# A change to a kernel

A Trainium2 kernel in Tile. Each change is traced through the code before it is run; then its result is given, and at the end why.

## The inputs

From the reference program:

~~~python
D_MODEL = 1024
BATCH = 1
SEQ = 1024
DEPTH = 1
DEC_BATCH = 8
DEC_SEQ = 8
PAST_LEN = 8192
PAGE_SIZE = 128
MIX_WIDTH = D_MODEL
A_GROUPS = 4
A_WIDTH = MIX_WIDTH // 2
A_CH = A_WIDTH // A_GROUPS
CHUNK = 128
R_HEADS = 4
R_WIDTH = MIX_WIDTH - A_WIDTH
R_DK = R_WIDTH // R_HEADS
R_DV = R_WIDTH // R_HEADS
RET_CHUNK = 128
ROPE_BASE = 10000.0
IN_WIDTH = 2 * A_WIDTH + 4 * R_WIDTH
N_MEM = 256
CA_HEADS = 4
CA_DH = D_MODEL // CA_HEADS
PEER_HEADS = 8
PEER_KEYS = 128
PEER_EXPERTS = PEER_KEYS * PEER_KEYS
PEER_TOPK = 16
PEER_DKEY = 256
PEER_DHALF = PEER_DKEY // 2
PEER_BLOCK = 128
ALPHA = (2 * DEPTH) ** 0.25
BETA = (8 * DEPTH) ** -0.25
LN_EPS = 1e-5
kernel_name = 'hybrid_gmlp_retention_peer_step'
_first_inputs = setup_inputs
_narrow_inputs = setup_inputs
~~~

The reference program's inputs, by name, type and shape:

~~~text
x_prompt: float32 [1, 1024, 1024]
x_sample: float32 [8, 8, 1024]
mem_prompt: float32 [1, 256, 1024]
cache_mem_k: float32 [1, 8, 256, 4, 256]
cache_mem_v: float32 [1, 8, 256, 4, 256]
state_ret: float32 [1, 8, 4, 128, 128]
w_in: float32 [1, 1024, 3072]
w_s: float32 [1, 4, 128, 128]
b_s: float32 [1, 4, 128]
gate_ln_g: float32 [1, 4, 128]
gate_ln_b: float32 [1, 4, 128]
ret_gn_g: float32 [1, 4, 128]
ret_gn_b: float32 [1, 4, 128]
w_o: float32 [1, 1024, 1024]
ln1_g: float32 [1, 1024]
ln1_b: float32 [1, 1024]
ca_wq: float32 [1, 1024, 1024]
ca_wk: float32 [1, 1024, 1024]
ca_wv: float32 [1, 1024, 1024]
ca_wo: float32 [1, 1024, 1024]
ln2_g: float32 [1, 1024]
ln2_b: float32 [1, 1024]
peer_wq: float32 [1, 1024, 2048]
peer_subkeys: float32 [1, 8, 2, 128, 128]
peer_u: float32 [1, 16384, 1024]
peer_v: float32 [1, 16384, 1024]
ln3_g: float32 [1, 1024]
ln3_b: float32 [1, 1024]
~~~

## The kernel

This version passes the check below. Parts that the changes do not touch are left out, as marked.

~~~python
from contextlib import ExitStack
import numpy as np
import concourse.bass as bass
import concourse.tile as tile
from concourse import mybir
from concourse._compat import with_exitstack
F32 = mybir.dt.float32
I32 = mybir.dt.int32
U32 = mybir.dt.uint32
AF = mybir.ActivationFunctionType
ALU = mybir.AluOpType
AX = mybir.AxisListType
D = 1024
NT = 8
SMP = 8
KB = 8
QK = 2
ALPHA = 2.0 ** 0.25
EPS = 1e-5
GAM = [1.0 - 2.0 ** (-5.0 - h) for h in range(4)]
BATCHES = [[0], [1, 2], [3, 4], [5, 6], [7, 8]]
NWB = 6
NG = 6
LAG = 4
NFL = 4
NEG = -3.0e38
def rows(t):
    return 64 if t == SMP else 128
C_OFF = {}
def _consts():
    f = np.float32
    i = np.arange(128, dtype=np.float64)
    cols = []
    off = [0]
    def put(name, a):
        a = np.asarray(a, np.float64).astype(f)
        full = np.zeros((128, int(np.prod(a.shape[1:]))), f)
        full[: a.shape[0]] = a.reshape(a.shape[0], -1)
        C_OFF[name] = (off[0], full.shape[1])
        off[0] += full.shape[1]
        cols.append(full)
    put("ident", np.eye(128))
    inv = (f(1.0) / (f(10000.0) ** (np.arange(64, dtype=f) / f(64)))).astype(f)
    pos = np.zeros((9, 128), f)
    for t in range(8):
        pos[t] = np.arange(128) + 128 * t
    pos[8] = 8192 + np.arange(128) % 8
    ang = (pos[:, :, None] * inv[None, None, :]).astype(f)
    global ROT
    ROT = np.ascontiguousarray(np.stack([np.cos(ang), np.sin(ang)], 2).reshape(9, 128, 128).astype(f))
    g = np.array(GAM)
    s = i[:64] % 8
    bb = i[:64] // 8
    put("qd", np.stack([g[None] ** (i[:, None] + 1), np.pad(g[None] ** (s[:, None] + 1), ((0, 64), (0, 0)))], 1))
    put("kd", np.stack([g[None] ** (127 - i[:, None]), np.pad(g[None] ** (7 - s[:, None]), ((0, 64), (0, 0)))], 1))
    m = (i[None, :] >= i[:, None])[:, None, :] * g[None, :, None] ** (-(i[:, None, None] + 1))
    put("mask", m)
    ms = ((s[None, :] >= s[:, None]) & (bb[None, :] == bb[:, None]))[:, None, :] * g[None, :, None] ** (-(s[:, None, None] + 1))
    put("mask_s", ms)
    put("tri", (i[None, :] >= i[:, None]) * 1.0)
    put("tri_s", ((s[None, :] >= s[:, None]) & (bb[None, :] == bb[:, None])) * 1.0)
    put("bm", (bb[:, None] == np.arange(8)[None]) * 1.0)
    put("i16", np.tile(np.arange(16.0)[None], (128, 1)))
    return np.concatenate(cols, 1)
CONST = _consts()
class Weights:
    def __init__(self, nc, pool, seq, src):
        self.nc, self.pool, self.seq, self.src = nc, pool, seq, src
        self.tiles = {}
        self.loaded = 0
        self.done = 0
        self.load()
    def load(self):
        while self.loaded < len(self.seq) and self.loaded < self.done + NWB:
            name, c, q = self.seq[self.loaded]
            w = self.pool.tile([128, QK, 512], F32, name="w", tag="w", bufs=NWB)
            self.nc.sync.dma_start(w, self.src[name][c, q])
            self.tiles[self.loaded] = w
            self.loaded += 1
    def mm(self, i, p, lT, last):
        for k in range(KB):
            u = (KB // QK) * i + k // QK
            self.nc.tensor.matmul(p, lhsT=lT(k), rhs=self.tiles[u][:, k % QK, :], start=k == 0, stop=k == KB - 1)
            if last and k % QK == QK - 1:
                del self.tiles[u]
                self.done += 1
                self.load()
@with_exitstack
def body(ctx: ExitStack, tc: tile.TileContext, a):
    nc = tc.nc
    sb = ctx.enter_context(tc.tile_pool(name="sb", bufs=1))
    ps = ctx.enter_context(tc.tile_pool(name="ps", bufs=1, space=bass.MemoryType.PSUM))
    dr = ctx.enter_context(tc.tile_pool(name="dr", bufs=1, space=bass.MemoryType.DRAM))
    ctx.enter_context(tc.manual_schedule())
    def T(shape, tag, bufs=1, dt=F32):
        return sb.tile(shape, dt, name=tag, tag=tag, bufs=bufs)
    def MM():
        return ps.tile([128, 512], F32, name="mm", tag="mm", bufs=3)
    def SM():
        return ps.tile([128, 512], F32, name="sm", tag="sm", bufs=3)
    def bc(ap1d, n, P=128):
        return bass.AP(tensor=ap1d.tensor, offset=ap1d.offset, ap=[[0, P], [1, n]])
    cst = T([128, CONST.shape[1]], "cst")
    nc.scalar.dma_start(cst, a["const"])
    def C(name, P=128):
        o, n = C_OFF[name]
        return cst[:P, o:o + n]
    ident = C("ident")
    i16 = C("i16")
    qdv = C("qd").rearrange("p (t h) -> p t h", t=2)
    kdv = C("kd").rearrange("p (t h) -> p t h", t=2)
    maskv = C("mask").rearrange("p (h i) -> p h i", h=4)
    maskv_s = C("mask_s").rearrange("p (h i) -> p h i", h=4)
    seq = []
    plan = []
    for bi, batch in enumerate(BATCHES):
        for name, n in (("w_in", 6), ("wk", 2), ("wv", 2), ("w_o", 2), ("wq", 2), ("wo", 2), ("pq", 4)):
            if name in ("wk", "wv") and bi:
# ... lines 119 to 129 left out
    S = T([128, 4, 128], "S")
    gl = T([128, 4, 512], "gl")
    diag = None
    mhalf = T([128, 1], "mhalf")
    nc.vector.memset(mhalf, -0.5)
    def load_small():
        nc.scalar.dma_start(wsT, a["wsT"])
        nc.scalar.dma_start(wsS, a["wsS"])
        nc.scalar.dma_start(bsT, a["bsT"])
        nc.scalar.dma_start(bsS, a["bsS"])
        for j, n in enumerate(("gate_ln_g", "gate_ln_b", "ret_gn_g", "ret_gn_b")):
            nc.scalar.dma_start(gl[:, j, :], bc(a[n], 512))
        nc.vector.tensor_tensor(wsT, wsT, C("tri").unsqueeze(1).to_broadcast([128, 4, 128]), op=ALU.mult)
        nc.vector.tensor_tensor(wsS, wsS, C("tri_s", 64).unsqueeze(1).to_broadcast([64, 4, 64]), op=ALU.mult)
        nc.vector.memset(S, 0.0)
    done = {}
    st = {}
    def stats(src, P, n, tag):
        b = T([128, 2, 6], "bn_" + tag, 2)
        w = min(n, 512)
        for j in range(n // w):
            nc.vector.bn_stats(b[:P, j, :], src[:, j * w:(j + 1) * w])
        mv = T([128, 4], "mv_" + tag, 3)
        nc.vector.bn_aggr(mv[:P, 0:2], b[:P, :n // w, :].rearrange("p a b -> p (a b)"))
        nc.vector.tensor_scalar(mv[:P, 2:3], mv[:P, 1:2], EPS, None, op0=ALU.add)
        nc.gpsimd.tensor_tensor(mv[:P, 2:3], mv[:P, 2:3], mhalf[:P], op=ALU.pow)
        nc.vector.scalar_tensor_tensor(mv[:P, 3:4], mv[:P, 0:1], -1.0, mv[:P, 2:3], op0=ALU.mult, op1=ALU.mult)
        return mv
    def norm(out, src, mv, P):
        nc.scalar.activation(out, src, AF.Identity, bias=mv[:P, 3:4], scale=mv[:P, 2:3])
    def transposes(src, P, n):
        p = SM()
        for j in range(n):
            nc.tensor.transpose(p[:, j * P:(j + 1) * P], src[:P, j * 128:(j + 1) * 128], ident[:P, :P])
        return p
    def post_gate(t, c, p):
        P = rows(t)
# ... lines 167 to 189 left out
    def post_ret(t, h, p):
        P = rows(t)
# ... lines 192 to 211 left out
        nc.scalar.activation(kd, k, AF.Copy, scale=kdv[:P, kind, h:h + 1])
        yield
        tp = SM()
        nc.tensor.transpose(tp[:, 0:P], q, ident[:P, :P])
        nc.tensor.transpose(tp[:, 128:128 + P], k, ident[:P, :P])
        qk = T([128, 2, 128], "g2", 3)
        nc.scalar.activation(qk[:, :, :P], tp[:, :256].rearrange("p (a b) -> p a b", a=2)[:, :, :P], AF.Copy)
        if smp:
            S8 = T([128, 8, 128], "ckv", 3)
            nc.sync.dma_start(S8, a["state"].rearrange("(b h) p e -> h p b e", h=4)[h])
            nc.vector.tensor_copy(st["dg"][:, h % 2, :].rearrange("p (b x) -> p b x", x=72)[:, :, 0:8],
                                  tp[:, :64].rearrange("p (b x) -> p b x", x=8))
            vm = T([128, 8, 128], "ckv", 3)
            nc.vector.tensor_tensor(vm[:64], v.unsqueeze(1).to_broadcast([64, 8, 128]),
                                    C("bm", 64).unsqueeze(2).to_broadcast([64, 8, 128]), op=ALU.mult)
        yield
        ip = SM()
        nc.tensor.matmul(ip[:P, :P], lhsT=qk[:, 1, :P], rhs=qk[:, 0, :P], start=True, stop=True)
        im = T([128, 128], "im", 2)
        nc.vector.tensor_mul(im[:P, :P], ip[:P, :P], (maskv_s if smp else maskv)[:P, h, :])
        yield
        op = SM()
        nc.tensor.matmul(op[:P, :128], lhsT=im[:P, :P], rhs=v, start=True, stop=False)
        if smp:
            for b in range(8):
                nc.tensor.matmul(op[:P, :128], lhsT=st["dg"][:, h % 2, b * 64:b * 64 + 64], rhs=S8[:, b, :],
                                 start=False, stop=b == 7)
            sn = T([128, 8, 128], "ckv", 3)
            for j in range(2):
                kv = SM()
                nc.tensor.matmul(kv, lhsT=kd, rhs=vm[:64, 4 * j:4 * j + 4, :].rearrange("p a b -> p (a b)"),
                                 start=True, stop=True)
                nc.vector.scalar_tensor_tensor(sn[:, 4 * j:4 * j + 4, :].rearrange("p a b -> p (a b)"),
                                               S8[:, 4 * j:4 * j + 4, :].rearrange("p a b -> p (a b)"), GAM[h] ** 8, kv,
                                               op0=ALU.mult, op1=ALU.add)
            nc.scalar.dma_start(a["rs_out"].rearrange("(b h) p e -> h p b e", h=4)[h], sn)
# ... lines 248 to 255 left out
        mv = stats(op[:P, :128], P, 128, "r")
        on = T([128, 128], "on", 2)
# ... lines 258 to 263 left out
    def to_aT(src, t, key):
        P = rows(t)
        aT = T([128, 8, 128], "aT", 3)
        st[key, t] = aT
        for j in range(2):
            p = transposes(src[:, j * 512:(j + 1) * 512], P, 4)
            dst = aT[:, 4 * j:4 * j + 4, :P]
            nc.scalar.activation(dst, p[:, :4 * P].rearrange("p (a b) -> p a b", a=4), AF.Copy)
    def post_cat(t):
        to_aT(st.pop(("cat", t)), t, "catT")
        yield
    def xslice(t):
        return a["xs"] if t == SMP else a["xp"][t * 128:(t + 1) * 128, :]
    def post_res(t, c, p, key, res, which):
        P = rows(t)
# ... lines 279 to 293 left out
        mv = stats(pre[:P], P, 1024, "l")
# ... lines 295 to 298 left out
        if key == "x2":
            x2 = dr.tile([P, 1024], F32, name=f"x2d{t}")
            nc.sync.dma_start(x2, pre[:P])
            done["x2", t] = x2
        else:
            st[key, t] = pre
        yield
        to_aT(pre[:P], t, key + "T")
        yield
    def load_ln(which):
        g = T([128, 2, 1024], "lng", 1)
        for j, n in enumerate("gb"):
            nc.sync.dma_start(g[:, j, :], bc(a[f"ln{which}_{n}"], 1024))
        st["ln", which] = g
    def softmax(sc, P):
# ... lines 314 to 325 left out
    def post_att(t, c, p):
        P = rows(t)
# ... lines 328 to 330 left out
        tp = transposes(qc[:P], P, 4)
# ... lines 332 to 340 left out
        tp = transposes(pr[:P], P, 4)
# ... lines 342 to 347 left out
        for d in range(4):
            for mb in range(2):
                nc.tensor.matmul(cp[:, d * 128:(d + 1) * 128],
                                 lhsT=memv[:, mb, c * 512 + d * 128:c * 512 + (d + 1) * 128],
                                 rhs=pT[:, (d // 2) * 2 + mb, :], start=mb == 0, stop=mb == 1)
        nc.scalar.activation(st["caT", t][:, 4 * c:4 * c + 4, :P], cp[:, :4 * P].rearrange("p (a b) -> p a b", a=4),
                             AF.Copy)
        yield
    def post_att_s(c, p):
        t = SMP
        dg = st["dg"]
        dgv = dg.rearrange("p d (b x) -> p d b x", x=72)[:, :, :, 0:8]
        qc = T([128, 512], "g1", 3)
        nc.scalar.activation(qc[:64], p[:64], AF.Copy, scale=1.0 / 16.0)
        if c == 0:
            st["caT", t] = T([128, 8, 128], "aT", 3)
        tp = transposes(qc[:64], 64, 4)
        qT = T([128, 4, 128], "g2", 3)
        nc.scalar.activation(qT[:, :, :64], tp[:, :256].rearrange("p (a b) -> p a b", a=4), AF.Copy)
        sc = SM()
        for h in range(2):
            nc.vector.tensor_copy(dgv, qT[:, 2 * h:2 * h + 2, :64].rearrange("p d (b x) -> p d b x", x=8))
            for b in range(8):
                kb = T([128, 2, 256], "ckv", 3)
                nc.sync.dma_start(kb, a["ckT"][b, 2 * c + h])
                for j in range(2):
                    nc.tensor.matmul(sc[:64, h * 256:(h + 1) * 256], lhsT=dg[:, j, b * 64:b * 64 + 64], rhs=kb[:, j, :],
                                     start=b == 0 and j == 0, stop=b == 7 and j == 1)
        pr = softmax(sc, 64)
        tp = transposes(pr[:64], 64, 4)
        pT = T([128, 4, 128], "g4", 2)
        nc.scalar.activation(pT[:, :, :64], tp[:, :256].rearrange("p (a b) -> p a b", a=4), AF.Copy)
        cp = SM()
        for h in range(2):
            nc.vector.tensor_copy(dgv, pT[:, 2 * h:2 * h + 2, :64].rearrange("p d (b x) -> p d b x", x=8))
            for b in range(8):
                vb = T([128, 2, 256], "ckv", 3)
                nc.sync.dma_start(vb, a["cv"][b].rearrange("(mb p) d -> p mb d", p=128)[:, :, c * 512 + h * 256:c * 512 + h * 256 + 256])
                for mb in range(2):
                    nc.tensor.matmul(cp[:64, h * 256:(h + 1) * 256], lhsT=dg[:, mb, b * 64:b * 64 + 64], rhs=vb[:, mb, :],
                                     start=b == 0 and mb == 0, stop=b == 7 and mb == 1)
        ca = T([128, 512], "g1", 3)
        nc.scalar.activation(ca[:64], cp[:64], AF.Copy)
        cp = transposes(ca[:64], 64, 4)
        nc.scalar.activation(st["caT", t][:, 4 * c:4 * c + 4, :64], cp[:, :256].rearrange("p (a b) -> p a b", a=4), AF.Copy)
        yield
    def post_peer(t, c, p, sub):
        P = rows(t)
        if c == 0:
            st["eid", t] = T([128, 128], "eid", 2)
            done["gw", t] = T([128, 128], "gw", NFL)
            done["ix", t] = T([128, 128], "ix", NFL, I32)
            done["ixT", t] = T([128, 128], "ixT", NFL, I32)
        q = T([128, 512], "g1", 3)
        nc.scalar.activation(q[:P], p[:P], AF.Copy)
        yield
        tp = transposes(q[:P], P, 4)
        qT = T([128, 4, 128], "g2", 3)
        nc.scalar.activation(qT[:, :, :P], tp[:, :4 * P].rearrange("p (a b) -> p a b", a=4), AF.Copy)
# ... lines 407 to 449 left out
        ij = T([128, 2, 2, 16], "ij", 2)
        siv = sif[:P].rearrange("p (h c) e -> p c h e", c=2)
        for w in range(2):
# ... lines 453 to 456 left out
            for j in range(2):
                nc.vector.tensor_tensor(oh[:P, j], oh[:P, j], siv[:, w, j, :].unsqueeze(1).to_broadcast([P, 16, 16]),
                                        op=ALU.mult)
            nc.vector.tensor_reduce(ij[:P, w], oh[:P], axis=AX.X, op=ALU.add)
        eid = st["eid", t]
        nc.vector.scalar_tensor_tensor(eid[:P, c * 32:(c + 1) * 32].rearrange("p (h e) -> p h e", h=2), ij[:P, 0], 128.0,
                                       ij[:P, 1], op0=ALU.mult, op1=ALU.add)
        nc.vector.tensor_copy(done["ix", t][:P, c * 32:(c + 1) * 32], eid[:P, c * 32:(c + 1) * 32])
        gw = done["gw", t]
        sm = T([128, 4], "smx", 2)
        nc.vector.tensor_scalar(sm[:P, 0:2], fv[:P, :, 0], -1.0, None, op0=ALU.mult)
        for j in range(2):
            nc.scalar.activation(gw[:P, c * 32 + j * 16:c * 32 + j * 16 + 16], fv[:P, j, :], AF.Exp, bias=sm[:P, j:j + 1],
                                 accum_out=sm[:P, 2 + j:3 + j])
        nc.vector.reciprocal(sm[:P, 2:4], sm[:P, 2:4])
        for j in range(2):
            nc.vector.tensor_scalar(gw[:P, c * 32 + j * 16:c * 32 + j * 16 + 16],
                                    gw[:P, c * 32 + j * 16:c * 32 + j * 16 + 16], sm[:P, 2 + j:3 + j], None, op0=ALU.mult)
        done["u", t, c] = True
        yield
        if c == 3:
            tp = SM()
            nc.tensor.transpose(tp[:, :P], eid[:P], ident[:P, :P])
            nc.vector.tensor_copy(done["ixT", t][:, :P], tp[:, :P])
            done["v", t] = True
        yield
    active = []
    def add(t, g):
        active.append((t, g))
        step_all()
    def step_all():
        for e in list(active):
            try:
                next(e[1])
            except StopIteration:
                active.remove(e)
    def drain(t):
        while any(e[0] == t for e in active):
            step_all()
    def post_mem(which, c, mb, p):
        mk = T([128, 512], "g1", 3)
        nc.scalar.activation(mk, p, AF.Copy)
        nc.scalar.dma_start(a["mk_out" if which == "wk" else "mv_out"][mb * 128:(mb + 1) * 128, c * 512:(c + 1) * 512], mk)
        if which == "wv":
            nc.vector.tensor_copy(memv[:, mb, c * 512:(c + 1) * 512], mk)
            yield
            return
        yield
        tp = transposes(mk, 128, 4)
        nc.vector.tensor_copy(memkT[:, 4 * c:4 * c + 4, mb * 128:(mb + 1) * 128], tp.rearrange("p (a b) -> p a b", a=4))
        yield
    W = Weights(nc, sb, seq, a)
    def front():
        memT = [T([128, 8, 128], "ckv", 3) for _ in range(2)]
        for i, (bi, name, c) in enumerate(plan):
            batch = BATCHES[bi]
            if name == "w_in" and c == 0:
                while fin[0] < batch[-1] + 1 - NFL:
                    yield None
                for t in batch:
                    P = rows(t)
                    aT = T([128, 8, 128], "aT", 3)
                    nc.sync.dma_start(aT[:, :, :P], a["xsT"] if t == SMP else a["xpT"][t])
                    st["xT", t] = aT
                    st["cat", t] = T([128, 1024], "nat", 4)
                    st["rot", t] = T([128, 128], "rot", 3)
                    nc.scalar.dma_start(st["rot", t], a["rot"][t])
                if bi == 0:
                    load_small()
                    for mb in range(2):
                        nc.sync.dma_start(memT[mb], a["memT"][mb])
                if SMP in batch:
                    st["dg"] = T([128, 2, 576], "dg")
                    nc.vector.memset(st["dg"], 0.0)
            if name == "pq":
                sub = T([128, 4, 128], "sub", 2)
                nc.sync.dma_start(sub, a["subT"][:, 4 * c:4 * c + 4, :])
            if name == "w_o" and c == 0:
                load_ln(1)
            if name == "wo" and c == 0:
                load_ln(2)
            if name in ("wk", "wv"):
                for mb in range(2):
                    p = MM()
                    W.mm(i, p, lambda k: memT[mb][:, k, :], mb == 1)
                    add("m", post_mem(name, c, mb, p))
                    yield 7.5
                continue
            if name == "wq" and c == 0:
                drain("m")
            for t in batch:
                P = rows(t)
# ... lines 549 to 569 left out
                yield 9.0
        while active:
            step_all()
            yield 3.0
    fin = [0]
    jobs = []
    for t in range(9):
        P = rows(t)
        for k in range(128):
            jobs.append(("u", t, k))
        for r in range(32):
            for c in range(P // 32):
                jobs.append(("v", t, c * 32 + r))
    lng3 = T([128, 2, 1024], "lng3")
    def gathers():
        for j, n in enumerate("gb"):
            nc.sync.dma_start(lng3[:, j, :], bc(a[f"ln3_{n}"], 1024))
        Z = T([128, 16, 64], "Z")
        nc.vector.memset(Z, 0.0)
        bufs = {}
        x2s = {}
        hd = {}
        comb = {}
        wT = {}
        def use(m):
            kind, t, i = jobs[m]
            P = rows(t)
            g = bufs.pop(m)
            if kind == "u":
                if i == 0:
                    hd[t] = T([128, 128], "hd", 1)
                nc.vector.tensor_tensor_reduce(out=g[:P], in0=g[:P], in1=x2s[t][:P], scale=1.0, scalar=0.0, op0=ALU.mult,
                                               op1=ALU.add, accum_out=hd[t][:P, i:i + 1])
                if i == 127:
                    nc.scalar.activation(hd[t][:P], hd[t][:P], AF.Gelu_apprx_tanh)
                    nc.vector.tensor_mul(hd[t][:P], hd[t][:P], done["gw", t][:P])
                    tp = SM()
                    nc.tensor.transpose(tp[:, :P], hd[t][:P], ident[:P, :P])
                    wT[t] = T([128, 128], "wT", 1)
                    nc.vector.tensor_copy(wT[t][:, :P], tp[:, :P])
            else:
                c, r = i // 32, i % 32
                if i == 0:
                    comb[t] = [ps.tile([128, 512], F32, name="cb", tag="cb", bufs=2) for _ in range(2)]
                z = (r % 4) * 4
                if c == 0:
                    nc.vector.tensor_copy(Z[:, z:z + P // 32, 31], wT[t][:, :P].rearrange("p (c r) -> p r c", r=32)[:, r, :])
                for n in range(2):
                    nc.tensor.matmul(comb[t][n][32 * c:32 * c + 32, :], lhsT=Z[:, z + c, 31 - r:63 - r], rhs=g[:, n * 512:(n + 1) * 512],
                                     start=r == 0, stop=r == 31, tile_position=(0, 32 * c))
                if i == P - 1:
                    fin[0] = t + 1
                    y = x2s.pop(t)
                    for n in range(2):
                        nc.vector.scalar_tensor_tensor(y[:P, n * 512:(n + 1) * 512], y[:P, n * 512:(n + 1) * 512], ALPHA,
                                                       comb[t][n][:P], op0=ALU.mult, op1=ALU.add)
                    mv = stats(y[:P], P, 1024, "y")
                    norm(y[:P], y[:P], mv, P)
                    nc.vector.tensor_mul(y[:P], y[:P], lng3[:P, 0, :])
                    nc.vector.tensor_add(y[:P], y[:P], lng3[:P, 1, :])
                    nc.scalar.dma_start(a["ys_out"] if t == SMP else a["yp_out"][t * 128:(t + 1) * 128, :], y[:P])
        for m in range(len(jobs) + LAG):
            if m < len(jobs):
                kind, t, i = jobs[m]
                P = rows(t)
                need = ("u", t, i // 32) if kind == "u" else ("v", t)
                while need not in done:
                    yield None
                if kind == "u" and i == 0:
                    x2s[t] = T([128, 1024], "x2g", 2)
                    nc.sync.dma_start(x2s[t][:P], done["x2", t])
                g = T([128, 1024], "gbuf", NG)
                bufs[m] = g
                if kind == "u":
                    nc.gpsimd.indirect_dma_start(out=g[:P], out_offset=None, in_=a["U"],
                                                 in_offset=bass.IndirectOffsetOnAxis(ap=done["ix", t][:P, i:i + 1], axis=0))
                else:
                    nc.gpsimd.indirect_dma_start(out=g, out_offset=None, in_=a["V"],
                                                 in_offset=bass.IndirectOffsetOnAxis(ap=done["ixT", t][:, i:i + 1], axis=0))
            if m >= LAG:
                use(m - LAG)
            yield 1.5
    clocks = {"f": 0.0, "g": 0.0}
    gens = {"f": front(), "g": gathers()}
    while gens:
        n = min(gens, key=lambda s: clocks[s])
        try:
            d = next(gens[n])
        except StopIteration:
            del gens[n]
# ... lines 660 to 664 left out
def _w(w, n):
    w = w.reshape(KB // QK, QK, 128, n, 512)
    return np.ascontiguousarray(w.transpose(3, 0, 2, 1, 4))
def kernel(**inp):
# ... lines 669 to 673 left out
    A = np.arange(1024).reshape(2, 4, 128)
    R = np.arange(1024, 3072).reshape(4, 4, 128)
    cols = np.concatenate([np.concatenate([A[0, 2 * c], A[0, 2 * c + 1], A[1, 2 * c], A[1, 2 * c + 1]]) for c in range(2)]
                          + [R[:, h].reshape(-1) for h in range(4)])
    ins = {
# ... lines 679 to 690 left out
        "wsS": np.tile(x["w_s"][0][:, :8, :8], (1, 8, 8)).transpose(2, 0, 1),
        "bsT": x["b_s"][0].T,
        "bsS": np.tile(x["b_s"][0][:, :8], (1, 8)).T,
        "subT": x["peer_subkeys"][0].reshape(16, 128, 128).transpose(2, 0, 1),
        "U": x["peer_u"][0],
        "V": x["peer_v"][0],
    }
    for n in ("gate_ln_g", "gate_ln_b", "ret_gn_g", "ret_gn_b", "ln1_g", "ln1_b", "ln2_g", "ln2_b", "ln3_g", "ln3_b"):
        ins[n] = x[n].reshape(-1)
    for n, s, k in (("w_o", "w_o", 2), ("wq", "ca_wq", 2), ("wk", "ca_wk", 2), ("wv", "ca_wv", 2), ("wo", "ca_wo", 2),
                    ("pq", "peer_wq", 4)):
# ... lines 702 to 706 left out
    for n, v in ins.items():
        v = np.ascontiguousarray(v)
        arrays[f"in_{n}_dram"] = v
        args[n] = nc.dram_tensor(f"in_{n}_dram", v.shape, mybir.dt.from_np(v.dtype), kind="ExternalInput").ap()
    for n, s in outs.items():
        args[n] = nc.dram_tensor(f"{n}_dram", s, F32, kind="ExternalOutput").ap()
# ... lines 713 to 720 left out
~~~

## The check

Each version is built for the chip and then run in the instruction-level simulator with its race detector on. The run must end, and the outputs must be finite and agree with the reference within bounds. A version can fail by a data race, a semaphore race, a deadlock, NaN or inf, wrong values, a read of memory that it has not written, or a refusal by the build. The simulator fills memory that was never written with NaN and refuses most reads of bytes that still belong to an earlier tile. Tile gives a tile its slot at its first write; tiles of one tag take their slots in the order in which the code first writes them, while other ready work may be reordered; a deadlock over slots is found when the kernel is built.

## Change 1, to the kernel above

~~~diff
--- before.py
+++ after.py
@@ -5,6 +5,7 @@
 from concourse import mybir
 from concourse._compat import with_exitstack
 F32 = mybir.dt.float32
+F32R = mybir.dt.float32r
 I32 = mybir.dt.int32
 U32 = mybir.dt.uint32
 AF = mybir.ActivationFunctionType
@@ -18,11 +19,15 @@
 ALPHA = 2.0 ** 0.25
 EPS = 1e-5
 GAM = [1.0 - 2.0 ** (-5.0 - h) for h in range(4)]
-BATCHES = [[0], [1, 2], [3, 4], [5, 6], [7, 8]]
+BATCHES = [[0], [1, 2], [3, 8], [4, 5], [6, 7]]
 NWB = 6
 NG = 6
 LAG = 4
-NFL = 4
+NFL = 5
+GT = [0, 1, 2, 3, 8]
+DT = [4, 5, 6, 7]
+FB = 2
+COST_G = 2.2
 NEG = -3.0e38
 def rows(t):
     return 64 if t == SMP else 128
@@ -60,6 +65,7 @@
     put("tri", (i[None, :] >= i[:, None]) * 1.0)
     put("tri_s", ((s[None, :] >= s[:, None]) & (bb[None, :] == bb[:, None])) * 1.0)
     put("bm", (bb[:, None] == np.arange(8)[None]) * 1.0)
+    put("iota", np.tile(np.arange(128.0)[None], (128, 1)))
     put("i16", np.tile(np.arange(16.0)[None], (128, 1)))
     return np.concatenate(cols, 1)
 CONST = _consts()
@@ -88,25 +94,33 @@
 @with_exitstack
 def body(ctx: ExitStack, tc: tile.TileContext, a):
     nc = tc.nc
-    sb = ctx.enter_context(tc.tile_pool(name="sb", bufs=1))
-    ps = ctx.enter_context(tc.tile_pool(name="ps", bufs=1, space=bass.MemoryType.PSUM))
+    pg = ctx.enter_context(tc.tile_pool(name="pg", bufs=1))
+    pc = ctx.enter_context(tc.tile_pool(name="pc", bufs=1, space=bass.MemoryType.PSUM))
     dr = ctx.enter_context(tc.tile_pool(name="dr", bufs=1, space=bass.MemoryType.DRAM))
     ctx.enter_context(tc.manual_schedule())
+    fctx = ExitStack()
+    sb = fctx.enter_context(tc.tile_pool(name="sb", bufs=1))
+    ps = fctx.enter_context(tc.tile_pool(name="ps", bufs=1, space=bass.MemoryType.PSUM))
     def T(shape, tag, bufs=1, dt=F32):
         return sb.tile(shape, dt, name=tag, tag=tag, bufs=bufs)
+    def TG(shape, tag, bufs=1, dt=F32):
+        return pg.tile(shape, dt, name=tag, tag=tag, bufs=bufs)
     def MM():
         return ps.tile([128, 512], F32, name="mm", tag="mm", bufs=3)
     def SM():
         return ps.tile([128, 512], F32, name="sm", tag="sm", bufs=3)
     def bc(ap1d, n, P=128):
         return bass.AP(tensor=ap1d.tensor, offset=ap1d.offset, ap=[[0, P], [1, n]])
-    cst = T([128, CONST.shape[1]], "cst")
+    cst = TG([128, CONST.shape[1]], "cst")
     nc.scalar.dma_start(cst, a["const"])
     def C(name, P=128):
         o, n = C_OFF[name]
         return cst[:P, o:o + n]
     ident = C("ident")
     i16 = C("i16")
+    iota = C("iota")
+    gsc = dr.tile([16, 128, 128, 32], F32, name="gsc")
+    x2Td = {t: dr.tile([128, 8, 128], F32, name=f"x2T{t}") for t in DT}
     qdv = C("qd").rearrange("p (t h) -> p t h", t=2)
     kdv = C("kd").rearrange("p (t h) -> p t h", t=2)
     maskv = C("mask").rearrange("p (h i) -> p h i", h=4)
@@ -130,7 +144,7 @@
     S = T([128, 4, 128], "S")
     gl = T([128, 4, 512], "gl")
     diag = None
-    mhalf = T([128, 1], "mhalf")
+    mhalf = TG([128, 1], "mhalf")
     nc.vector.memset(mhalf, -0.5)
     def load_small():
         nc.scalar.dma_start(wsT, a["wsT"])
@@ -145,11 +159,11 @@
     done = {}
     st = {}
     def stats(src, P, n, tag):
-        b = T([128, 2, 6], "bn_" + tag, 2)
+        b = TG([128, 2, 6], "bn_" + tag, 2)
         w = min(n, 512)
         for j in range(n // w):
             nc.vector.bn_stats(b[:P, j, :], src[:, j * w:(j + 1) * w])
-        mv = T([128, 4], "mv_" + tag, 3)
+        mv = TG([128, 4], "mv_" + tag, 3)
         nc.vector.bn_aggr(mv[:P, 0:2], b[:P, :n // w, :].rearrange("p a b -> p (a b)"))
         nc.vector.tensor_scalar(mv[:P, 2:3], mv[:P, 1:2], EPS, None, op0=ALU.add)
         nc.gpsimd.tensor_tensor(mv[:P, 2:3], mv[:P, 2:3], mhalf[:P], op=ALU.pow)
@@ -217,11 +231,13 @@
         qk = T([128, 2, 128], "g2", 3)
         nc.scalar.activation(qk[:, :, :P], tp[:, :256].rearrange("p (a b) -> p a b", a=2)[:, :, :P], AF.Copy)
         if smp:
-            S8 = T([128, 8, 128], "ckv", 3)
+            big = T([128, 4096], "big")
+            S8, vm, sn = (big[:, j * 1024:(j + 1) * 1024].rearrange("p (b e) -> p b e", b=8) for j in range(3))
+            dg = big[:, 3072:3648]
+            nc.vector.memset(dg, 0.0)
             nc.sync.dma_start(S8, a["state"].rearrange("(b h) p e -> h p b e", h=4)[h])
-            nc.vector.tensor_copy(st["dg"][:, h % 2, :].rearrange("p (b x) -> p b x", x=72)[:, :, 0:8],
+            nc.vector.tensor_copy(dg.rearrange("p (b x) -> p b x", x=72)[:, :, 0:8],
                                   tp[:, :64].rearrange("p (b x) -> p b x", x=8))
-            vm = T([128, 8, 128], "ckv", 3)
             nc.vector.tensor_tensor(vm[:64], v.unsqueeze(1).to_broadcast([64, 8, 128]),
                                     C("bm", 64).unsqueeze(2).to_broadcast([64, 8, 128]), op=ALU.mult)
         yield
@@ -234,9 +250,8 @@
         nc.tensor.matmul(op[:P, :128], lhsT=im[:P, :P], rhs=v, start=True, stop=False)
         if smp:
             for b in range(8):
-                nc.tensor.matmul(op[:P, :128], lhsT=st["dg"][:, h % 2, b * 64:b * 64 + 64], rhs=S8[:, b, :],
+                nc.tensor.matmul(op[:P, :128], lhsT=dg[:, b * 64:b * 64 + 64], rhs=S8[:, b, :],
                                  start=False, stop=b == 7)
-            sn = T([128, 8, 128], "ckv", 3)
             for j in range(2):
                 kv = SM()
                 nc.tensor.matmul(kv, lhsT=kd, rhs=vm[:64, 4 * j:4 * j + 4, :].rearrange("p a b -> p (a b)"),
@@ -304,6 +319,8 @@
             st[key, t] = pre
         yield
         to_aT(pre[:P], t, key + "T")
+        if key == "x2" and t in DT:
+            nc.sync.dma_start(x2Td[t], st["x2T", t])
         yield
     def load_ln(which):
         g = T([128, 2, 1024], "lng", 1)
@@ -355,7 +372,10 @@
         yield
     def post_att_s(c, p):
         t = SMP
-        dg = st["dg"]
+        big = T([128, 4096], "big")
+        ring = [big[:, j * 512:(j + 1) * 512].rearrange("p (a b) -> p a b", a=2) for j in range(5)]
+        dg = big[:, 2560:3712].rearrange("p (d x) -> p d x", d=2)
+        nc.vector.memset(dg, 0.0)
         dgv = dg.rearrange("p d (b x) -> p d b x", x=72)[:, :, :, 0:8]
         qc = T([128, 512], "g1", 3)
         nc.scalar.activation(qc[:64], p[:64], AF.Copy, scale=1.0 / 16.0)
@@ -368,7 +388,7 @@
         for h in range(2):
             nc.vector.tensor_copy(dgv, qT[:, 2 * h:2 * h + 2, :64].rearrange("p d (b x) -> p d b x", x=8))
             for b in range(8):
-                kb = T([128, 2, 256], "ckv", 3)
+                kb = ring[(8 * h + b) % 5]
                 nc.sync.dma_start(kb, a["ckT"][b, 2 * c + h])
                 for j in range(2):
                     nc.tensor.matmul(sc[:64, h * 256:(h + 1) * 256], lhsT=dg[:, j, b * 64:b * 64 + 64], rhs=kb[:, j, :],
@@ -381,7 +401,7 @@
         for h in range(2):
             nc.vector.tensor_copy(dgv, pT[:, 2 * h:2 * h + 2, :64].rearrange("p d (b x) -> p d b x", x=8))
             for b in range(8):
-                vb = T([128, 2, 256], "ckv", 3)
+                vb = ring[(16 + 8 * h + b) % 5]
                 nc.sync.dma_start(vb, a["cv"][b].rearrange("(mb p) d -> p mb d", p=128)[:, :, c * 512 + h * 256:c * 512 + h * 256 + 256])
                 for mb in range(2):
                     nc.tensor.matmul(cp[:64, h * 256:(h + 1) * 256], lhsT=dg[:, mb, b * 64:b * 64 + 64], rhs=vb[:, mb, :],
@@ -393,11 +413,15 @@
         yield
     def post_peer(t, c, p, sub):
         P = rows(t)
+        dn = t in DT
         if c == 0:
-            st["eid", t] = T([128, 128], "eid", 2)
-            done["gw", t] = T([128, 128], "gw", NFL)
-            done["ix", t] = T([128, 128], "ix", NFL, I32)
-            done["ixT", t] = T([128, 128], "ixT", NFL, I32)
+            st["eid", t] = T([128, 2, 128], "eid", 2)
+            if dn:
+                done["gw", t] = T([128, 128], "gwd", 2)
+            else:
+                done["gw", t] = TG([128, 128], "gw", NFL)
+                done["ix", t] = TG([128, 128], "ix", NFL, I32)
+                done["ixT", t] = TG([128, 128], "ixT", NFL, I32)
         q = T([128, 512], "g1", 3)
         nc.scalar.activation(q[:P], p[:P], AF.Copy)
         yield
@@ -459,9 +483,12 @@
                                         op=ALU.mult)
             nc.vector.tensor_reduce(ij[:P, w], oh[:P], axis=AX.X, op=ALU.add)
         eid = st["eid", t]
-        nc.vector.scalar_tensor_tensor(eid[:P, c * 32:(c + 1) * 32].rearrange("p (h e) -> p h e", h=2), ij[:P, 0], 128.0,
-                                       ij[:P, 1], op0=ALU.mult, op1=ALU.add)
-        nc.vector.tensor_copy(done["ix", t][:P, c * 32:(c + 1) * 32], eid[:P, c * 32:(c + 1) * 32])
+        if dn:
+            nc.vector.tensor_copy(eid[:, :, c * 32:(c + 1) * 32].rearrange("p c (h e) -> p c h e", h=2), ij)
+        else:
+            nc.vector.scalar_tensor_tensor(eid[:P, 0, c * 32:(c + 1) * 32].rearrange("p (h e) -> p h e", h=2), ij[:P, 0],
+                                           128.0, ij[:P, 1], op0=ALU.mult, op1=ALU.add)
+            nc.vector.tensor_copy(done["ix", t][:P, c * 32:(c + 1) * 32], eid[:P, 0, c * 32:(c + 1) * 32])
         gw = done["gw", t]
         sm = T([128, 4], "smx", 2)
         nc.vector.tensor_scalar(sm[:P, 0:2], fv[:P, :, 0], -1.0, None, op0=ALU.mult)
@@ -474,9 +501,33 @@
                                     gw[:P, c * 32 + j * 16:c * 32 + j * 16 + 16], sm[:P, 2 + j:3 + j], None, op0=ALU.mult)
         done["u", t, c] = True
         yield
-        if c == 3:
+        if c == 3 and dn:
             tp = SM()
-            nc.tensor.transpose(tp[:, :P], eid[:P], ident[:P, :P])
+            for j, src in enumerate((eid[:, 0, :], eid[:, 1, :], gw)):
+                nc.tensor.transpose(tp[:, j * 128:(j + 1) * 128], src, ident)
+            kt = T([128, 3, 128], "kt", 2)
+            nc.scalar.activation(kt, tp[:, :384].rearrange("p (a b) -> p a b", a=3), AF.Copy)
+            yield
+            n = DT.index(t)
+            for q in range(4):
+                gs = T([128, 128, 32], "big")
+                for tt in range(0, 32, 4):
+                    g4 = SM()
+                    for r in range(4):
+                        tok = q * 32 + tt + r
+                        oh = T([128, 2, 128], "ohd", 4)
+                        nc.vector.tensor_scalar(oh[:, 0, :], iota, kt[:, 1, tok:tok + 1], None, op0=ALU.is_equal)
+                        nc.vector.tensor_scalar(oh[:, 1, :], iota, kt[:, 0, tok:tok + 1], kt[:, 2, tok:tok + 1],
+                                                op0=ALU.is_equal, op1=ALU.mult)
+                        nc.tensor.matmul(g4[:, r * 128:(r + 1) * 128], lhsT=oh[:, 0, :], rhs=oh[:, 1, :], start=True,
+                                         stop=True)
+                    nc.scalar.activation(gs[:, :, tt:tt + 4].rearrange("p i t -> p t i"),
+                                         g4.rearrange("p (t i) -> p t i", t=4), AF.Copy)
+                    yield
+                nc.sync.dma_start(gsc[4 * n + q], gs)
+        elif c == 3:
+            tp = SM()
+            nc.tensor.transpose(tp[:, :P], eid[:P, 0, :], ident[:P, :P])
             nc.vector.tensor_copy(done["ixT", t][:, :P], tp[:, :P])
             done["v", t] = True
         yield
@@ -507,11 +558,11 @@
         yield
     W = Weights(nc, sb, seq, a)
     def front():
-        memT = [T([128, 8, 128], "ckv", 3) for _ in range(2)]
+        memT = T([128, 2, 8, 128], "big")
         for i, (bi, name, c) in enumerate(plan):
             batch = BATCHES[bi]
             if name == "w_in" and c == 0:
-                while fin[0] < batch[-1] + 1 - NFL:
+                while fin[0] + NFL < sum(1 for x in GT if x <= batch[-1]):
                     yield None
                 for t in batch:
                     P = rows(t)
@@ -523,11 +574,7 @@
                     nc.scalar.dma_start(st["rot", t], a["rot"][t])
                 if bi == 0:
                     load_small()
-                    for mb in range(2):
-                        nc.sync.dma_start(memT[mb], a["memT"][mb])
-                if SMP in batch:
-                    st["dg"] = T([128, 2, 576], "dg")
-                    nc.vector.memset(st["dg"], 0.0)
+                    nc.sync.dma_start(memT, a["memT"].rearrange("m p k t -> p m k t"))
             if name == "pq":
                 sub = T([128, 4, 128], "sub", 2)
                 nc.sync.dma_start(sub, a["subT"][:, 4 * c:4 * c + 4, :])
@@ -538,7 +585,7 @@
             if name in ("wk", "wv"):
                 for mb in range(2):
                     p = MM()
-                    W.mm(i, p, lambda k: memT[mb][:, k, :], mb == 1)
+                    W.mm(i, p, lambda k: memT[:, mb, k, :], mb == 1)
                     add("m", post_mem(name, c, mb, p))
                     yield 7.5
                 continue
@@ -573,61 +620,176 @@
             yield 3.0
     fin = [0]
     jobs = []
-    for t in range(9):
+    for t in GT:
         P = rows(t)
         for k in range(128):
             jobs.append(("u", t, k))
         for r in range(32):
             for c in range(P // 32):
                 jobs.append(("v", t, c * 32 + r))
-    lng3 = T([128, 2, 1024], "lng3")
+    def finish(y, t, lg, lb):
+        P = rows(t)
+        mv = stats(y[:P], P, 1024, "y")
+        norm(y[:P], y[:P], mv, P)
+        nc.vector.tensor_mul(y[:P], y[:P], lg[:P])
+        nc.vector.tensor_add(y[:P], y[:P], lb[:P])
+        nc.scalar.dma_start(a["ys_out"] if t == SMP else a["yp_out"][t * 128:(t + 1) * 128, :], y[:P])
+    def dense():
+        ctx2 = ctx.enter_context(ExitStack())
+        pd = ctx2.enter_context(tc.tile_pool(name="pd", bufs=1))
+        pp = ctx2.enter_context(tc.tile_pool(name="pp", bufs=1, space=bass.MemoryType.PSUM))
+        def TD(shape, tag, bufs=1, dt=F32):
+            return pd.tile(shape, dt, name=tag, tag=tag, bufs=bufs)
+        def split(hi, lo, raw):
+            nc.scalar.activation(hi, raw, AF.Copy)
+            nc.vector.tensor_tensor(lo, raw, hi.bitcast(F32), op=ALU.subtract)
+        nd = len(DT)
+        NB = 128
+        xh = TD([128, 8, nd * 128], "xh", 1, F32R)
+        xl = TD([128, 8, nd * 128], "xl", 1, F32R)
+        raw, Uw, Vw, Gb = {}, {}, {}, {}
+        NR = 2
+        def load_u(i):
+            if i < NB:
+                raw["u", i] = TD([128, 8, 128], "ur", NR)
+                nc.sync.dma_start(raw["u", i], a["Ud"][i])
+        def load_v(i):
+            if i < NB:
+                raw["v", i] = TD([128, 1024], "vr", NR)
+                nc.sync.dma_start(raw["v", i], a["V"][i * 128:(i + 1) * 128, :])
+        def load_g(q):
+            if q < NB // 4:
+                Gb[q] = TD([128, 16, 4, 32], "G", 2)
+                nc.sync.dma_start(Gb[q].rearrange("p g i t -> p g (i t)"),
+                                  gsc[:, :, 4 * q:4 * q + 4, :].rearrange("g p i t -> p g (i t)"))
+        def split_u(i):
+            if i < NB:
+                h, l = TD([128, 8, 128], "uh", 2, F32R), TD([128, 8, 128], "ul", 2, F32R)
+                split(h, l, raw.pop(("u", i)))
+                Uw[i] = (h, l)
+                load_u(i + NR)
+        def split_v(i):
+            if i < NB:
+                h, l = TD([128, 1024], "vh", FB + 1, F32R), TD([128, 1024], "vl", FB + 1, F32R)
+                split(h, l, raw.pop(("v", i)))
+                Vw[i] = (h, l)
+                load_v(i + NR)
+        lg, lb = TD([128, 1024], "lg"), TD([128, 1024], "lb")
+        nc.sync.dma_start(lg, bc(a["ln3_g"], 1024))
+        nc.sync.dma_start(lb, bc(a["ln3_b"], 1024))
+        acc = []
+        for n, t in enumerate(DT):
+            r = TD([128, 1024], "vr", NR)
+            r3 = r.rearrange("p (k t) -> p k t", k=8)
+            nc.sync.dma_start(r3, x2Td[t])
+            split(xh[:, :, n * 128:(n + 1) * 128], xl[:, :, n * 128:(n + 1) * 128], r3)
+            y = TD([128, 1024], "acc", nd)
+            nc.sync.dma_start(y, done["x2", t])
+            acc.append(y)
+        for i in range(NR):
+            load_u(i)
+            load_v(i)
+        load_g(0)
+        load_g(1)
+        split_u(0)
+        split_u(1)
+        A = {}
+        def do_h(i):
+            h, l = Uw.pop(i)
+            p = pp.tile([128, nd * 128], F32, name="h", tag="h", bufs=2)
+            for k in range(8):
+                for j, (w, x) in enumerate(((h, xh), (h, xl), (l, xh))):
+                    nc.tensor.matmul(p, lhsT=w[:, k, :], rhs=x[:, k, :], start=k == 0 and j == 0, stop=k == 7 and j == 2)
+            ga = TD([128, nd * 128], "ga", 2)
+            nc.scalar.activation(ga, p, AF.Gelu_apprx_tanh)
+            nc.vector.tensor_tensor(ga.rearrange("p (g t) -> p g t", t=32), ga.rearrange("p (g t) -> p g t", t=32),
+                                    Gb[i // 4][:, :, i % 4, :], op=ALU.mult)
+            ah, al = TD([128, nd * 128], "ah", 2 * FB, F32R), TD([128, nd * 128], "al", 2 * FB, F32R)
+            split(ah, al, ga)
+            A[i] = (ah, al)
+            if i % 4 == 3:
+                del Gb[i // 4]
+                load_g(i // 4 + 2)
+        for i in range(FB):
+            do_h(i)
+            split_u(i + 2)
+            split_v(i)
+            yield 5.5
+        for f in range(NB // FB):
+            for i in range((f + 1) * FB, (f + 2) * FB):
+                if i < NB:
+                    do_h(i)
+                    split_u(i + 2)
+                    yield 5.5
+            for n, t in enumerate(DT):
+                o = [pp.tile([128, 512], F32, name="o", tag="o", bufs=4) for _ in range(2)]
+                for b in range(FB):
+                    i = f * FB + b
+                    for ia, iv in ((0, 0), (0, 1), (1, 0)):
+                        for j in range(2):
+                            nc.tensor.matmul(o[j], lhsT=A[i][ia][:, n * 128:(n + 1) * 128],
+                                             rhs=Vw[i][iv][:, j * 512:(j + 1) * 512],
+                                             start=b == 0 and ia + iv == 0, stop=b == FB - 1 and ia == 1)
+                for j in range(2):
+                    y = acc[n][:, j * 512:(j + 1) * 512]
+                    nc.vector.scalar_tensor_tensor(y, y, ALPHA if f == 0 else 1.0, o[j], op0=ALU.mult, op1=ALU.add)
+                if f == NB // FB - 1:
+                    finish(acc[n], t, lg, lb)
+                if n == nd - 1:
+                    for b in range(FB):
+                        del A[f * FB + b], Vw[f * FB + b]
+                        split_v((f + 1) * FB + b)
+                yield 2.8
+    def main():
+        yield from front()
+        fctx.close()
+        yield from dense()
     def gathers():
-        for j, n in enumerate("gb"):
-            nc.sync.dma_start(lng3[:, j, :], bc(a[f"ln3_{n}"], 1024))
-        Z = T([128, 16, 64], "Z")
+        Z = TG([128, 16, 64], "Z")
         nc.vector.memset(Z, 0.0)
         bufs = {}
         x2s = {}
         hd = {}
         comb = {}
         wT = {}
+        fl = {}
         def use(m):
             kind, t, i = jobs[m]
             P = rows(t)
             g = bufs.pop(m)
             if kind == "u":
                 if i == 0:
-                    hd[t] = T([128, 128], "hd", 1)
+                    hd[t] = TG([128, 128], "hd", 1)
                 nc.vector.tensor_tensor_reduce(out=g[:P], in0=g[:P], in1=x2s[t][:P], scale=1.0, scalar=0.0, op0=ALU.mult,
                                                op1=ALU.add, accum_out=hd[t][:P, i:i + 1])
                 if i == 127:
                     nc.scalar.activation(hd[t][:P], hd[t][:P], AF.Gelu_apprx_tanh)
                     nc.vector.tensor_mul(hd[t][:P], hd[t][:P], done["gw", t][:P])
-                    tp = SM()
+                    tp = pc.tile([128, 512], F32, name="cb", tag="cb", bufs=2)
                     nc.tensor.transpose(tp[:, :P], hd[t][:P], ident[:P, :P])
-                    wT[t] = T([128, 128], "wT", 1)
+                    wT[t] = TG([128, 128], "wT", 1)
                     nc.vector.tensor_copy(wT[t][:, :P], tp[:, :P])
             else:
                 c, r = i // 32, i % 32
                 if i == 0:
-                    comb[t] = [ps.tile([128, 512], F32, name="cb", tag="cb", bufs=2) for _ in range(2)]
+                    comb[t] = [pc.tile([128, 512], F32, name="cb", tag="cb", bufs=2) for _ in range(2)]
                 z = (r % 4) * 4
                 if c == 0:
                     nc.vector.tensor_copy(Z[:, z:z + P // 32, 31], wT[t][:, :P].rearrange("p (c r) -> p r c", r=32)[:, r, :])
                 for n in range(2):
                     nc.tensor.matmul(comb[t][n][32 * c:32 * c + 32, :], lhsT=Z[:, z + c, 31 - r:63 - r], rhs=g[:, n * 512:(n + 1) * 512],
                                      start=r == 0, stop=r == 31, tile_position=(0, 32 * c))
+                if i == P - 1 - LAG:
+                    fl[t] = [TG([128, 1024], "gbuf", NG) for _ in range(3)]
+                    for d, src in zip(fl[t], (done["x2", t], bc(a["ln3_g"], 1024), bc(a["ln3_b"], 1024))):
+                        nc.sync.dma_start(d[:P] if d is fl[t][0] else d, src)
                 if i == P - 1:
-                    fin[0] = t + 1
-                    y = x2s.pop(t)
+                    fin[0] += 1
+                    y, lg, lb = fl.pop(t)
                     for n in range(2):
                         nc.vector.scalar_tensor_tensor(y[:P, n * 512:(n + 1) * 512], y[:P, n * 512:(n + 1) * 512], ALPHA,
                                                        comb[t][n][:P], op0=ALU.mult, op1=ALU.add)
-                    mv = stats(y[:P], P, 1024, "y")
-                    norm(y[:P], y[:P], mv, P)
-                    nc.vector.tensor_mul(y[:P], y[:P], lng3[:P, 0, :])
-                    nc.vector.tensor_add(y[:P], y[:P], lng3[:P, 1, :])
-                    nc.scalar.dma_start(a["ys_out"] if t == SMP else a["yp_out"][t * 128:(t + 1) * 128, :], y[:P])
+                    finish(y, t, lg, lb)
         for m in range(len(jobs) + LAG):
             if m < len(jobs):
                 kind, t, i = jobs[m]
@@ -636,9 +798,9 @@
                 while need not in done:
                     yield None
                 if kind == "u" and i == 0:
-                    x2s[t] = T([128, 1024], "x2g", 2)
+                    x2s[t] = TG([128, 1024], "x2g", 1)
                     nc.sync.dma_start(x2s[t][:P], done["x2", t])
-                g = T([128, 1024], "gbuf", NG)
+                g = TG([128, 1024], "gbuf", NG)
                 bufs[m] = g
                 if kind == "u":
                     nc.gpsimd.indirect_dma_start(out=g[:P], out_offset=None, in_=a["U"],
@@ -648,9 +810,9 @@
                                                  in_offset=bass.IndirectOffsetOnAxis(ap=done["ixT", t][:, i:i + 1], axis=0))
             if m >= LAG:
                 use(m - LAG)
-            yield 1.5
+            yield COST_G
     clocks = {"f": 0.0, "g": 0.0}
-    gens = {"f": front(), "g": gathers()}
+    gens = {"f": main(), "g": gathers()}
     while gens:
         n = min(gens, key=lambda s: clocks[s])
         try:
@@ -694,6 +856,7 @@
         "subT": x["peer_subkeys"][0].reshape(16, 128, 128).transpose(2, 0, 1),
         "U": x["peer_u"][0],
         "V": x["peer_v"][0],
+        "Ud": x["peer_u"][0].reshape(128, 128, 8, 128).transpose(0, 3, 2, 1),
     }
     for n in ("gate_ln_g", "gate_ln_b", "ret_gn_g", "ret_gn_b", "ln1_g", "ln1_b", "ln2_g", "ln2_b", "ln3_g", "ln3_b"):
         ins[n] = x[n].reshape(-1)
~~~

### Trace

1. Inventory, in diff order.
- Header: `F32R`; `BATCHES` moves tile 8 beside tile 3; `NFL` 5; `GT` and `DT` split the tiles; `FB`, `COST_G`.
- `_consts`: one 128-column `iota`.
- Pools: `pg` and `pc` live throughout; `sb` and `ps` live in `fctx`; DRAM tiles `gsc` and `x2Td` are new.
- `mhalf` and the `stats` tiles move to `pg`.
- `post_ret`: S8, vm, sn and dg become slices of one `big` tile (16384 B, one buffer).
- `post_res`: x2T is stored to DRAM for `DT`.
- `post_att_s`: a five-part ring and dg inside `big`.
- `post_peer`: for `DT`, two-part `eid`, `kt`, `ohd`, gs in `big`, g4 from `sm`, result to `gsc`.
- `front`: memT in `big`; new throttle test.
- `finish`, `dense`, `main` are new. `gathers`: `x2g` has one buffer, the transpose uses `cb`, and three `gbuf` tiles hold x2, gain and bias.
- Host: `Ud`.

2. PSUM count. First phase: mm 3 + sm 3 + cb 2 = 8 banks. Dense phase: h 2 + o 4 + cb 2 = 8, opened after `fctx.close()`. It fits the eight banks that the Trainium skill's PSUM page gives.

3. SBUF in the dense phase. xh and xl take 32768; ur and vr 16384; G 16384; uh and ul 16384; vh and vl 24576; lg and lb 8192; acc 16384; ga 4096; ah and al 16384. That is 151552 B. `pg`: gbuf 24576, x2g 4096, Z 4096, gw/ix/ixT 7680, cst 1256 × 4 = 5024, hd and wT 1024, and small tiles, near 47000 B. The total is near 198500 of about 212992 B. The `sb` total cannot be formed, because declarations are left out.

4. Do the new dense values line up? `oh[:, 0]` compares with `kt[:, 1]` (second index) and is lhsT, so the output partition is the second index. `oh[:, 1]` puts the weight at the first index in the free dimension. In dense, block i is the first index and the partition is the row in the block, as in `a["V"][i * 128:(i + 1) * 128, :]`; `Ud` has that row last, and as lhsT it gives the output partition. `Gb` reads `gsc[:, :, 4 * q:4 * q + 4, :]` with g = 4n + q, so column g*32 + t is token n*128 + q*32 + t. The indices agree. Each g4 group starts and stops within one matmul, so a later start in the bank harms no open sum.

5. `big` in `post_ret`. Is head 1's `big` written before head 0 is finished with its own? From allocation to the last use (the sn store) there are two printed yields. If each head brings one `add` for tile 3 and one for tile 8, there are two steps per head. Head 0's last segment then runs in the same `step_all` as head 1's allocation, and head 0 comes earlier in `active`. No overlap follows under that pattern; the calls themselves are in left-out `front` lines. `post_att_s` allocates and finishes within one segment, so it is closed too.

6. `big` in `post_peer`. Tiles 6 and 7 share the last batch. Each c == 3 generator yields after kt, then runs `gs = T([128, 128, 32], "big")` with eight yields per q, 32 in all. `step_all` advances every active generator once. If tile 7 is one step behind, the emitted order is: g4 and copy into gs6 (tt=0), copy into gs6 (tt=4), copy into gs7 (tt=0), copy into gs6 (tt=8).
The first write of gs7 needs the only `big` slot. Its release needs gs6's copies for tt=8 to 28 and the store to `gsc`. Those copies stand behind the gs7 copy on ScalarE, and `tc.manual_schedule()` makes every engine issue in the order written. That is a cycle.

7. Could reordering on ScalarE save step 6? Suppose gs6's copies pass gs7's blocked one. The g4 tiles come from `sm`, three buffers, first written in code order. Tile 7's g4 for tt=0, 4 and 8 cannot be drained, because their reader is the blocked copy. They hold all three banks, while gs6 still needs g4 tiles up to tt=28. The cycle remains.

8. Could something keep the two tiles apart? No printed line holds a lock, and `drain(t)` itself calls `step_all`, which advances both. The closing `while active: step_all()` does the same. The `add` calls are in left-out lines of `front`; only a drain between the two c == 3 adds would separate them. No printed line shows one.

9. `gbuf` in `gathers`, independent of that. Where does `i == P - 1 - LAG` fall? Jobs run r outer and c inner with i = c*32 + r. For P=128, i = 123 is c=3, r=27, at position 27*4 + 3 = 111. The last job, i = 127, is at position 127. The three `fl` tiles are therefore held for 16 further jobs, not 4.

10. Slots by hand, NG = 6. At the `fl` allocation, gathers 112 to 115 are live: 4 + 3 = 7 tiles for 6 slots, so the third `fl` write must wait for use 112, emitted later. From then on gathers have three slots. Gather m waits for use m-3, emitted one iteration after it. Midway, at m = 120, that use is PE work on data gathered earlier, so different queues could still progress.

11. The end of tile 0. The next jobs are tile 1's u jobs, positions 128, 129, 130, 131. The gather at 131 is issued on gpsimd before `use(127)`. The three free slots hold 128, 129 and 130, and `fl` holds the other three. A slot comes back in one of two ways:
- `fl` is released after `finish`, whose `stats` contains `nc.gpsimd.tensor_tensor(..., op=ALU.pow)`. That instruction stands behind gather 131 on the gpsimd queue.
- Slot 128 is released by `tensor_tensor_reduce` in `use(128)`, on VectorE. It stands behind `finish`'s VectorE work, which waits for the same pow.
Both lead back to gather 131. In the old code y was an `x2g` tile and the gain and bias were in `lng3`, so six slots served at most five live gathers. The change removed that margin.

12. Remaining places. The throttle `fin[0] + NFL < sum(...)` with NFL 5 and five gather tiles never holds, and `gw`, `ix`, `ixT` have five buffers, so nothing blocks there. In dense, ah and al have 2*FB = 4 buffers: two blocks in use and two ahead. vh and vl have three, and the next split of V follows the del of its block. `ur` and `vr` reload after their split. Whether the builder objects to the float32r bitcast is shown by no printed line; rounded tiles are written as F32R by ScalarE and VectorE.

13. Weighing. Two slot cycles stand: `gbuf` at the end of the first gathered tile (steps 9 to 11), resting on printed lines and in-order queues; and `big` shared by two interleaved dense tiles (steps 6 to 8), which survives even reordering of copies. Both would be found when the kernel is built, before any value is compared. An operand refusal is the lesser alternative. The forecast is a deadlock over slots.

Verdict before the run: it deadlocks (chance of passing: 6 in 100).

### Result

The version deadlocked.

~~~text
DeadlockException: Deadlock detected!
Tile gbuf_6620 (needed by I-6623, InstDMACopy from kernel.py::806) is waiting for a slot of tag 'gbuf' (without tag= or offset=, a tile's tag is its name) of pool 'pg' (bufs=6); all of that tag's slots are held by gbuf_6100, gbuf_6101, gbuf_6102, gbuf_6488, gbuf_6495, gbuf_6614.
Tile w_6984 (needed by I-6985, InstDMACopy from kernel.py::83) is waiting for a slot of tag 'w' (without tag= or offset=, a tile's tag is its name) of pool 'sb' (bufs=6); all of that tag's slots are held by w_6512, w_6516, w_6772, w_6776, w_6780, w_6784.
If the tiles on a line above must be live at the same time, raise bufs= for their tag or give some of them another tag.
  line 876, in kernel: with _tile.TileContext(nc) as tc:
~~~

## Trying a fix

Steps 9 to 11 found it: gbuf_6100 to gbuf_6102 are `fl`; gbuf_6488, gbuf_6495 and gbuf_6614 are gathers 128 to 130, gbuf_6620 is 131. The `w` line likely follows from that stall. Step 6's `big` cycle is mended too.

~~~diff
--- before.py
+++ after.py
@@ -23,5 +23,5 @@
 NWB = 6
 NG = 6
-LAG = 4
+LAG = 3
 NFL = 5
 GT = [0, 1, 2, 3, 8]
@@ -509,4 +509,7 @@
             nc.scalar.activation(kt, tp[:, :384].rearrange("p (a b) -> p a b", a=3), AF.Copy)
             yield
+            while lock:
+                yield
+            lock.append(t)
             n = DT.index(t)
             for q in range(4):
@@ -526,4 +529,5 @@
                     yield
                 nc.sync.dma_start(gsc[4 * n + q], gs)
+            lock.clear()
         elif c == 3:
             tp = SM()
@@ -532,4 +536,5 @@
             done["v", t] = True
         yield
+    lock = []
     active = []
     def add(t, g):
@@ -577,4 +582,8 @@
                     nc.sync.dma_start(memT, a["memT"].rearrange("m p k t -> p m k t"))
             if name == "pq":
+                if c == 0:
+                    for x in DT:
+                        if x not in batch:
+                            drain(x)
                 sub = T([128, 4, 128], "sub", 2)
                 nc.sync.dma_start(sub, a["subT"][:, 4 * c:4 * c + 4, :])
@@ -780,5 +789,5 @@
                     nc.tensor.matmul(comb[t][n][32 * c:32 * c + 32, :], lhsT=Z[:, z + c, 31 - r:63 - r], rhs=g[:, n * 512:(n + 1) * 512],
                                      start=r == 0, stop=r == 31, tile_position=(0, 32 * c))
-                if i == P - 1 - LAG:
+                if i == P - 1:
                     fl[t] = [TG([128, 1024], "gbuf", NG) for _ in range(3)]
                     for d, src in zip(fl[t], (done["x2", t], bc(a["ln3_g"], 1024), bc(a["ln3_b"], 1024))):
~~~

With `LAG` 3, the last `use` of a tile leaves three gathers; three `fl` tiles fill six slots, and `finish` is emitted before the next gather. `lock` lets one dense tile own `big`, and the drain frees `eid`, `gwd` and `kt` before tiles 6 and 7 need them. No space is added. The risks are left-out `front` lines and a refusal of the float32r operands in `dense`. These leave passing somewhat likelier than not. Chance of passing: 66 in 100.

The patched version passed the check.

The run confirms that the patches together clear the build and the checks in the simulator; the patched version was not run on a chip. The patch cures the `gbuf` cycle. It gives up one gather of prefetch and the early loads of x2, gain and bias. `lock` and the drain were not tested alone; both guess at left-out `front` lines, and the drain may add more order than needed. By the counts of steps 10 and 11, a separate tag for x2 would also break the cycle, but it needs another 4096 B in `pg`.

## Why change 1 failed

A slot wait is safe in in-order queues when the slot's release rests only on instructions emitted earlier. First writes of one tag keep code order, as the check states. `tc.manual_schedule()` makes every engine issue in the order written, so neither the pow nor the reduce can pass what stands before it.

Before the change, y stayed in its two-buffer `x2g` tile and gain and bias in `lng3`, so `gbuf` served gathers alone.

On a chip. The build stops while the instructions are being ordered, so no program exists and nothing reaches a chip.

The trace in hindsight. The forecast was right. Step 11 decided it, with steps 9 and 10 supplying the counts. Steps 6 to 8 named a second cycle over `big`; they lean on left-out `add` calls, and no run shows it, since the message names only `gbuf` and `w`. The patched version adds `lock` for it, but its pass does not prove that this was needed. Step 5 also leans on left-out `front` lines. The failing result does not settle step 5 or the float32r doubt of step 12. The patched version does bear on them: it leaves `post_ret` and the bitcast as they are, and it passed.

To carry over. When long-lived tiles are put under a ring's tag, count them plus every prefetched tile emitted before their release, and check whether that release needs, directly or through another queue, an instruction that stands behind a prefetch still waiting for a slot.
